# A change to a kernel

A Trainium2 kernel in Tile for eight cores. Each change is traced through the code before it is run; then its result is given, and at the end why.

## The inputs

From the reference program:

~~~python
D_MODEL = 1024
BATCH = 1
SEQ = 256
DEPTH = 1
CHUNK = 64
N_META = 16
META_PAD = CHUNK - N_META
D_MIX = D_MODEL
GLA_HEADS = 4
GLA_VAL = D_MIX // 2
GLA_DV = GLA_VAL // GLA_HEADS
GLA_KEY = GLA_VAL // 2
GLA_DK = GLA_KEY // GLA_HEADS
GLA_GATE_RANK = 16
GLA_TAU = 16.0
SSD_INNER = D_MIX - GLA_VAL
SSD_HEADDIM = 64
SSD_HEADS = SSD_INNER // SSD_HEADDIM
SSD_GROUPS = 2
SSD_HEADS_PER_GROUP = SSD_HEADS // SSD_GROUPS
SSD_STATE = 128
SSD_CONV = 4
SSD_CONV_CH = SSD_INNER + 2 * SSD_GROUPS * SSD_STATE
IN_SPLITS = (GLA_KEY, GLA_KEY, GLA_VAL, GLA_VAL, GLA_GATE_RANK, SSD_INNER, SSD_CONV_CH, SSD_HEADS)
D_IN_PROJ = sum(IN_SPLITS)
N_EXPERTS = 32
TOP_K = 4
D_FF = D_MODEL
SWIGLU_LIMIT = 7.0
SWIGLU_ALPHA = 1.702
MOE_BLOCK = 256
DEEPNORM_ALPHA = (2.0 * DEPTH) ** 0.25
DEEPNORM_BETA = (8.0 * DEPTH) ** -0.25
LN_EPS = 1e-5
RMS_EPS = 1e-6
kernel_name = "hymba_gla_ssd_deepnorm_moe"
~~~

The reference program's inputs, by name, type and shape, before any split over the cores:

~~~text
x: bfloat16 [1, 256, 1024]
meta_tokens: bfloat16 [16, 1024]
ln_in_g: bfloat16 [1024]
ln_in_b: bfloat16 [1024]
w_in: bfloat16 [1, 1024, 3096]
gla_w_a2: bfloat16 [1, 16, 256]
gla_b_a: bfloat16 [1, 256]
gla_norm_g: bfloat16 [1, 512]
ssd_conv_w: bfloat16 [1, 4, 1024]
ssd_conv_b: bfloat16 [1, 1024]
ssd_dt_bias: bfloat16 [1, 8]
ssd_a_log: bfloat16 [1, 8]
ssd_d: bfloat16 [1, 8]
ssd_norm_g: bfloat16 [1, 512]
w_out: bfloat16 [1, 1024, 1024]
ln1_g: bfloat16 [1, 1024]
ln1_b: bfloat16 [1, 1024]
router_w: bfloat16 [1, 1024, 32]
router_b: bfloat16 [1, 32]
moe_w_gate: bfloat16 [1, 32, 1024, 1024]
moe_w_up: bfloat16 [1, 32, 1024, 1024]
moe_b_gate: bfloat16 [1, 32, 1024]
moe_b_up: bfloat16 [1, 32, 1024]
moe_w_down: bfloat16 [1, 32, 1024, 1024]
moe_b_down: bfloat16 [1, 32, 1024]
ln2_g: bfloat16 [1, 1024]
ln2_b: bfloat16 [1, 1024]
~~~

## The kernel

This version passes the check below. Parts that the changes do not touch are left out, as marked.

~~~python
from concourse import mybir, bass
from concourse.kernels.custom_comms.mesh import tile_mesh_allgather_device, tile_mesh_alltoall_device
M8 = ("core_a", "core_b", "hbm")
M4 = ("core_a", "core_b")
CAP = 64
XC = 128
ALPHA = 2.0 ** 0.25
DEPTH = 4
PARTS = ((0, 512, 64), (512, 256, 32), (768, 256, 32))
def input_shard_spec():
    e = (None, M8, None, None)
    b = (None, M8, None)
    return {
        "moe_w_gate": e, "moe_w_up": e, "moe_w_down": e,
        "moe_b_gate": b, "moe_b_up": b, "moe_b_down": b,
        "gla_w_a2": (None, None, M4), "gla_b_a": (None, M4),
        "ssd_dt_bias": (None, M8), "ssd_a_log": (None, M8), "ssd_d": (None, M8),
    }
def kernel(tc, ins, outs):
    nc = tc.nc
    dt = mybir.dt
    bf, f32 = dt.bfloat16, dt.float32
    AF = mybir.ActivationFunctionType
    OP = mybir.AluOpType
    AX = mybir.AxisListType
    RG = [list(range(8))]
    out = outs[0]
    V, A, PE, G = nc.vector, nc.scalar, nc.tensor, nc.gpsimd
# ... lines 29 to 33 left out
    with contextlib.ExitStack() as es:
        cp = es.enter_context(tc.sbuf_pool(name="cp", bufs=1))
# ... lines 36 to 38 left out
        wu = cp.tile([128, 512], bf, name="wu")
        V.memset(wu[:], 0.0)
        eps = cp.tile([128, 2], f32, name="eps")
        V.memset(eps[:, 0:1], 1e-5)
        V.memset(eps[:, 1:2], 1e-6)
        def rstd(o, v, e):
            A.activation(out=o, in_=v, func=AF.Sqrt, bias=e)
            V.reciprocal(out=o, in_=o)
        idb = cp.tile([128, 128], bf, name="idb")
        V.memset(idb[:], 1.0)
        G.affine_select(out=idb[:], in_=idb[:], pattern=[[-1, 128]], compare_op=OP.is_equal, fill=0.0, base=0, channel_multiplier=1)
        onesb = cp.tile([128, 128], bf, name="onesb")
        V.memset(onesb[:], 1.0)
        T = m1.tile([128, 128], f32, name="T")
        V.memset(T[:], 1.0)
        V.memset(T[64:128, 0:64], 0.0)
        G.affine_select(out=T[:], in_=T[:], pattern=[[-1, 128]], compare_op=OP.is_gt, fill=0.0, base=0, channel_multiplier=1)
        T0 = m1.tile([128, 128], f32, name="T0")
        G.affine_select(out=T0[:], in_=T[:], pattern=[[0, 128]], compare_op=OP.is_gt, fill=0.0, base=16, channel_multiplier=-1)
        IND = m1.tile([128, 2, 2], f32, name="IND")
# ... lines 59 to 61 left out
        G.affine_select(out=IND[:, 1, 0:1], in_=IND[:, 0, 0:1], pattern=[[0, 1]], compare_op=OP.is_gt, fill=0.0, base=16, channel_multiplier=-1)
        Ls = cp.tile([128, 128], bf, name="Ls")
        G.affine_select(out=Ls[:], in_=onesb[:], pattern=[[1, 128]], compare_op=OP.is_gt, fill=0.0, base=0, channel_multiplier=-1)
        onesr = m1.tile([128, 272], bf, name="onesr")
        V.memset(onesr[:], 1.0)
        a1 = m1.tile([17, 272], bf, name="a1")
        V.memset(a1[:], 1.0)
        jk0 = cp.tile([128, 2], f32, name="jk0")
        A.activation(out=jk0[:], in_=eps[:], func=AF.Sqrt)
        jkv = cp.tile([128, 8], f32, name="jkv")
# ... lines 72 to 74 left out
        def ps(shape, d, tag, bufs):
            return psA.tile(shape, d, name=f"ps_{tag}", tag=tag, bufs=bufs)
        def warm(n):
            for _ in range(n):
                p = psA.tile([128, 512], f32, name="ps_warm", tag="ms", bufs=2)
                PE.matmul(out=p[:], lhsT=wu[:, 0:128], rhs=wu[:], start=True, stop=True)
        warm(14)
        x = ins["x"][0]
        P0 = cp.tile([16, 128], bf, name="P0")
        P1 = cp.tile([48, 128], bf, name="P1")
        V.memset(P1[:], 0.0)
        xm = m1.tile([16, 1024], bf, name="xm")
        xt = [m1.tile([128, 1024], bf, name=f"xt{t}") for t in range(2)]
        for t in range(2):
            nc.sync.dma_start(out=xt[t][:], in_=x[t * 128:(t + 1) * 128, :])
        A.dma_start(out=xm[:], in_=ins["meta_tokens"][:, :])
        r8 = lambda n: ins[n][:].rearrange("(k p) -> k p", p=128)
        A.dma_start(out=P0[0:8, :], in_=r8("ln_in_g"))
        A.dma_start(out=P0[8:16, :], in_=r8("ln_in_b"))
        win = ins["w_in"][0].rearrange("(k p) c -> p k c", p=128)
        W = m1.tile([128, 8, 658], bf, name="W")
        cA, cK, cQ, cB, cC = 0, 16, 274, 402, 530
        pa, pc = pid // 2, pid // 4
        def wl(col, n, src):
            nc.sync.dma_start(out=W[:, :, col:col + n], in_=win[:, :, src])
        wl(cA, 16, slice(1536, 1552))
        wt = {}
        stream, small = [], []
        def wdma(o, i):
            d = nc.sync.dma_start(out=o, in_=i)
            if len(stream) >= DEPTH:
                tc.add_manual_dep(d.ins, stream[-DEPTH].ins.name, mybir.DependencyInfo(mybir.DependencyClass.Sync, mybir.DependencyReason.DATA), reason="bound the queue")
            stream.append(d)
            if small and len(stream) > 1:
                o, i = small.pop(0)
                nc.sync.dma_start(out=o, in_=i)
        gate0 = wp.tile([128, 8192], bf, name="wgate", tag="w")
# ... lines 112 to 121 left out
        wa = m1.tile([17, 64], bf, name="wa")
        nc.sync.dma_start(out=wa[0:16, :], in_=ins["gla_w_a2"][0])
        nc.sync.dma_start(out=wa[16:17, :], in_=ins["gla_b_a"][:, :])
        sc = cp.tile([128, 3], bf, name="sc")
        for i, n in enumerate(("ssd_dt_bias", "ssd_a_log", "ssd_d")):
            nc.sync.dma_start(out=sc[:, i:i + 1], in_=ins[n][:, :].broadcast_to([128, 1]))
        cw, cb = ins["ssd_conv_w"][0], ins["ssd_conv_b"]
        pcg = pidg // 4
        G.dma_start(out=P1[0:4, 64:128], in_=cw[:, ds(pidg * 64, 64)])
        G.dma_start(out=P1[4:8, :], in_=cw[:, ds(pcg * 128 + 512, 128)])
        G.dma_start(out=P1[8:12, :], in_=cw[:, ds(pcg * 128 + 768, 128)])
        G.dma_start(out=P1[12:13, 64:128], in_=cb[:, ds(pidg * 64, 64)])
        G.dma_start(out=P1[13:14, :], in_=cb[:, ds(pcg * 128 + 512, 128)])
        G.dma_start(out=P1[14:15, :], in_=cb[:, ds(pcg * 128 + 768, 128)])
        G.dma_start(out=P1[16:24, :], in_=ins["ln1_g"][0].rearrange("(k p) -> k p", p=128))
        G.dma_start(out=P1[24:32, :], in_=ins["ln1_b"][0].rearrange("(k p) -> k p", p=128))
        G.dma_start(out=P1[32:40, 0:64], in_=ins["gla_norm_g"][0].rearrange("(r p) -> r p", p=64))
        G.dma_start(out=P1[32:40, 64:128], in_=ins["ssd_norm_g"][0].rearrange("(r p) -> r p", p=64))
        G4 = cp.tile([8, 64], bf, name="G4")
        def wload(n, e):
            first = (n, e) == ("gate", 0)
            t_ = gate0 if first else wp.tile([128, 8192], bf, name=f"w{n}", tag="w")
            tv = t_[:].rearrange("p (k c) -> p k c", k=8)
            v = ins[f"moe_w_{n}"][0, e].rearrange("(k p) c -> p k c", p=128)
            for k in range(1 if first else 0, 8):
                wdma(tv[:, k, :], v[:, k, :])
            wt[n, e] = tv
        def dload(j, e0):
            c0, n, _ = PARTS[j]
            m = 1024 // n
            t_ = wp.tile([128, 8192], bf, name=f"wd{j}", tag="w")
            tv = t_[:].rearrange("p (e k c) -> p e k c", e=m, k=8)
            for e in range(m):
                v = ins["moe_w_down"][0, e0 + e].rearrange("(k p) c -> p k c", p=128)
                for k in range(0, 8, m):
                    wdma(tv[:, e, k:k + m, :], v[:, k:k + m, c0:c0 + n])
                wt["down", j, e0 + e] = tv[:, e]
        Wo = cp.tile([128, 8, 128], bf, name="Wo")
        wo = ins["w_out"][0]
        rwf = cp.tile([128, 8, 32], bf, name="rwf")
        gb8 = cp.tile([128, 2, 8], bf, name="gb8")
        rws = cp.tile([128, 33], bf, name="rws")
        rbb = cp.tile([128, 32], bf, name="rbb")
        Bg = cp.tile([64, 128], bf, name="Bg")
        Bd = cp.tile([128, 1024], bf, name="Bd")
        for i, v in enumerate((ins["ln_in_g"], ins["ln_in_b"], ins["ln1_g"], ins["ln1_b"])):
            v = v[:] if len(v.shape) == 1 else v[0]
            small.append((G4[2 * i:2 * i + 1, :], v[ds(pid * 64, 64)].unsqueeze(0)))
            small.append((G4[2 * i + 1:2 * i + 2, :].rearrange("o (h c) -> o h c", h=2), v[512:1024].rearrange("(h q) -> h q", h=2)[:, ds(pid * 32, 32)].unsqueeze(0)))
        for u in range(2):
            for c0, _, w in PARTS:
                lo = c0 // 8
                small.append((Wo[64 * u:64 * u + 64, :, lo:lo + w], wo[512 * u:512 * u + 512, ds(pid * w + c0, w)].rearrange("(r p) c -> p r c", p=64)))
        small.append((rwf[:], ins["router_w"][0].rearrange("(p k) e -> p k e", k=8)))
        small.append((gb8[:, 0, :], ins["ln1_g"][0].rearrange("(p k) -> p k", k=8)))
        small.append((gb8[:, 1, :], ins["ln1_b"][0].rearrange("(p k) -> p k", k=8)))
        for c0, _, w in PARTS:
            lo = c0 // 8
            small.append((rws[lo:lo + w, 0:32], ins["router_w"][0][ds(pid * w + c0, w), :]))
            small.append((rws[lo:lo + w, 32:33], ins["ln1_g"][0][ds(pid * w + c0, w)].unsqueeze(1)))
        small.append((rbb[:], ins["router_b"][:, :].broadcast_to([128, 32])))
        g2r = cp.tile([2, 1024], bf, name="g2r")
        for i, n in enumerate(("ln2_g", "ln2_b")):
            small.append((g2r[i:i + 1, :], ins[n][:, :]))
        for i, n in enumerate(("moe_b_gate", "moe_b_up")):
            small.append((Bg[32 * i:32 * i + 32, :], ins[n][0].rearrange("e (f p) -> (e f) p", p=128)))
        small.append((Bd[0:4, :], ins["moe_b_down"][0]))
        for e in range(4):
            wload("gate", e)
            wload("up", e)
        pp = ps([128, 16], bf, "tr", 2)
        PE.transpose(out=pp[:], in_=P0[:], identity=idb[0:16, 0:16])
        PT0 = cp.tile([128, 16], f32, name="PT0")
        V.tensor_copy(PT0[:], pp[:])
        GI, BI = 0, 8
        CX, CBI, G1, B1, NG = 0, 12, 16, 24, 32
        hT = m1.tile([128, 8, 272], bf, name="hT")
        mvs = m1.tile([128, 3, 2], f32, name="mvs")
        rsv = m1.tile([128, 3], f32, name="rsv")
        xns = []
        tiles = [(xt[0], 128, 16), (xt[1], 128, 144), (xm, 16, 0)]
        jm = m1.tile([16, 1024], bf, name="xn2")
        ms1 = m1.tile([16, 2], f32, name="ms1")
        A.activation(out=jm[:], in_=xm[:], func=AF.Copy, scale=1.0 / 1024, accum_out=mvs[0:16, 2, 0:1])
        nm0 = m1.tile([16, 1], f32, name="nm0")
        A.mul(out=nm0[:], in_=mvs[0:16, 2, 0:1], mul=-1.0)
        A.activation(out=jm[:], in_=xm[:], func=AF.Square, bias=nm0[:], accum_out=ms1[:, 0:1])
        A.activation(out=rsv[0:16, 2:3], in_=ms1[:, 0:1], func=AF.Sqrt, bias=eps[0:16, 0:1], scale=1.0 / 1024)
        for i in range(2):
            st = m1.tile([128, 2, 6], f32, name=f"st{i}")
            for j in range(2):
                V.bn_stats(out=st[:, j, :], in_=xt[i][:, j * 512:(j + 1) * 512])
            V.bn_aggr(out=mvs[:, i, :], in_=st[:])
            A.activation(out=rsv[:, i:i + 1], in_=mvs[:, i, 1:2], func=AF.Sqrt, bias=eps[:, 0:1])
        trs = [ps([128, 2, 272], bf, "pj", 4) for _ in range(4)]
        for i, (xx, n, c0) in enumerate(tiles):
            V.reciprocal(out=rsv[0:n, i:i + 1], in_=rsv[0:n, i:i + 1])
            xn = jm if i == 2 else m1.tile([n, 1024], bf, name=f"xn{i}")
            V.tensor_scalar(out=xn[:], in0=xx[:], scalar1=mvs[0:n, i, 0:1], scalar2=rsv[0:n, i:i + 1], op0=OP.subtract, op1=OP.mult)
            for k in range(8):
                PE.transpose(out=trs[k // 2][:, k % 2, c0:c0 + n], in_=xn[:, k * 128:(k + 1) * 128], identity=idb[0:n, 0:n])
            warm(2)
        for k in range(8):
            if (k // 2) % 2:
# ... lines 226 to 228 left out
        def proj_cm(lo, m):
            p = ps([128, 272], f32, "pj", 4)
            for k in range(8):
                PE.matmul(out=p[0:m, :], lhsT=W[:, k, lo:lo + m], rhs=hT[:, k, :], start=(k == 0), stop=(k == 7))
            return p
        pa1 = proj_cm(cA, 16)
        V.tensor_copy(a1[0:16, :], pa1[0:16, :])
        pp1 = ps([128, 48], bf, "tr", 2)
        PE.transpose(out=pp1[:], in_=P1[:], identity=idb[0:48, 0:48])
        PT = cp.tile([128, 48], f32, name="PT")
        V.tensor_copy(PT[:], pp1[:])
        PTh = m1.tile([128, 16], f32, name="PTh")
        V.tensor_scalar(out=PTh[:], in0=PT[:, 0:16], scalar1=0.5, scalar2=None, op0=OP.mult)
        diag = m1.tile([128, 15, 128], bf, name="diag")
# ... lines 243 to 246 left out
        for t in range(3):
            p = ps([128, 257], f32, "pj", 4)
            for k in range(8):
                PE.matmul(out=p[:], lhsT=hT[:, k, win_c[t]:win_c[t] + 128], rhs=W[:, k, cK:cK + 257], start=(k == 0), stop=(k == 7))
            tm.append(p)
        pg = ps([128, 3, 64], f32, "ms", 2)
        for t in range(3):
            PE.matmul(out=pg[:, t, :], lhsT=a1[:, win_c[t]:win_c[t] + 128], rhs=wa[:], start=True, stop=True)
        SP_ = m1.tile([128, 3, 65], f32, name="SP_")
        kv = m1.tile([128, 3, 128], bf, name="kv")
        hx = m1.tile([128, 2, 128], f32, name="hx")
# ... lines 258 to 263 left out
        ea = m1.tile([128, 1], f32, name="ea")
# ... lines 265 to 267 left out
        d128 = m1.tile([128, 3, 128], f32, name="d128")
        V.tensor_copy(d128[:], SP_[:, :, 64:65].broadcast_to([128, 3, 128]))
        psf = ps([128, 3, 65], f32, "ms", 2)
        for t in range(3):
            PE.matmul(out=psf[:, t, :], lhsT=(T if t else T0)[:], rhs=SP_[:, t, :], start=True, stop=True)
        ptot = ps([128, 12], f32, "ms", 2)
        for t in range(3):
            ind = IND[:, 0 if t else 1, :]
            PE.matmul(out=ptot[0:64, 2 * t:2 * t + 2], lhsT=SP_[:, t, 0:64], rhs=ind, start=True, stop=True)
            PE.matmul(out=ptot[:, 6 + 2 * t:8 + 2 * t], lhsT=d128[:, t, :], rhs=ind, start=True, stop=True)
        esf = m1.tile([128, 3, 65], f32, name="esf")
        A.activation(out=esf[:, :, 0:64], in_=psf[:, :, 0:64], func=AF.Exp, scale=-1.0 / 16)
        A.activation(out=esf[:, :, 64:65], in_=psf[:, :, 64:65], func=AF.Exp, scale=ea[:])
        etg = m1.tile([64, 6], f32, name="etg")
        A.activation(out=etg[:], in_=ptot[0:64, 0:6], func=AF.Exp, scale=-1.0 / 16)
        ets = m1.tile([128, 6], f32, name="ets")
        A.activation(out=ets[:], in_=ptot[:, 6:12], func=AF.Exp, scale=ea[:])
        kd = m1.tile([128, 3, 64], bf, name="kd")
        V.tensor_tensor(out=kd[:], in0=kv[:, :, 0:64], in1=esf[:, :, 0:64], op=OP.mult)
        wd_ = m1.tile([128, 3], f32, name="wd_")
        V.tensor_tensor(out=wd_[:], in0=SP_[:, :, 64], in1=esf[:, :, 64], op=OP.mult)
        iof = m1.tile([128, XC], f32, name="iof")
        G.iota(iof[:], pattern=[[1, XC]], base=1, channel_multiplier=0, allow_small_or_imprecise_dtypes=True)
        iot = cp.tile([128, XC], bf, name="iot")
        G.tensor_copy(iot[:], iof[:])
        idf = cp.tile([128, 128], f32, name="idf")
        G.tensor_copy(idf[:], idb[:])
        E4 = cp.tile([128, 4, CAP], bf, name="E4")
        G.memset(E4[:], 2.0)
        G.affine_select(out=E4[:], in_=E4[:], pattern=[[-1, 4], [0, CAP]], compare_op=OP.is_equal, fill=0.0, base=0, channel_multiplier=1)
        D8 = cp.tile([8, 8, 64], bf, name="D8")
        G.memset(D8[:], 1.0)
        G.affine_select(out=D8[:], in_=D8[:], pattern=[[-1, 8], [0, 64]], compare_op=OP.is_equal, fill=0.0, base=0, channel_multiplier=1)
        Wos = Wo
        for r in range(8):
            G.tensor_scalar(out=Wos[:, r, :], in0=Wo[:, r, :], scalar1=PT[:, NG + r:NG + r + 1], scalar2=None, op0=OP.mult)
        ups = []
        qT = m1.tile([64, 272], bf, name="qT")
        for g, (lo, nm) in enumerate(((cQ, "x"), (cB, "b"), (cC, "c"))):
            p = proj_cm(lo, 128)
            up = m1.tile([128, 275], bf, name=f"up{nm}")
            V.memset(up[:, 0:3], 0.0)
            if g == 1:
                A.copy(out=up[:, 3:275], in_=p[:])
            else:
                V.tensor_copy(up[:, 3:275], p[:])
            if g == 0:
                V.tensor_scalar(out=qT[:], in0=up[0:64, 3:275], scalar1=0.125, scalar2=None, op0=OP.mult)
            ups.append(up)
        cvs = []
        for g in range(3):
            p = ps([128, 272], f32, "pj", 4)
            for j in range(4):
                PE.matmul(out=p[:], lhsT=diag[:, 4 * g + j, :], rhs=ups[g][:, j:j + 272], start=(j == 0), stop=False)
            PE.matmul(out=p[:], lhsT=diag[:, 12 + g, :], rhs=onesr[:], start=False, stop=True)
            th = m1.tile([128, 272], f32, name=f"th{g}", tag="th", bufs=2)
            A.activation(out=th[:], in_=p[:], func=AF.Tanh)
            cv = m1.tile([128, 272], bf, name=f"cv{g}")
            V.scalar_tensor_tensor(out=cv[:], in0=th[:], scalar=1.0, in1=p[:], op0=OP.add, op1=OP.mult)
            cvs.append(cv)
        thz = m1.tile([128, 2, 128], f32, name="thz")
        A.activation(out=thz[:], in_=hx[:], func=AF.Tanh)
        sl = m1.tile([128, 2, 128], f32, name="sl")
        V.scalar_tensor_tensor(out=sl[:], in0=thz[:], scalar=1.0, in1=hx[:], op0=OP.add, op1=OP.mult)
        gm = m1.tile([8, 8, 64], bf, name="gm")
        G.tensor_tensor(out=gm[:], in0=D8[:], in1=G4[:].unsqueeze(1).broadcast_to([8, 8, 64]), op=OP.mult)
        pgs = ps([128, 512], f32, "ms", 2)
        PE.matmul(out=pgs[:], lhsT=onesb[0:8, :], rhs=gm[:].rearrange("p j c -> p (j c)"), start=True, stop=True)
        gsl = cp.tile([128, 4, 128], f32, name="gsl")
        A.mul(out=gsl[:].rearrange("p j c -> p (j c)"), in_=pgs[:], mul=ALPHA)
        ahs = cp.tile([128, 2, 128], f32, name="ahs")
        for t in range(2):
            for c0, _, w in PARTS:
                G.tensor_scalar(out=ahs[:, t, c0 // 8:c0 // 8 + w], in0=xt[t][:, ds(pidg * w + c0, w)], scalar1=mvs[:, t, 0:1], scalar2=rsv[:, t:t + 1], op0=OP.subtract, op1=OP.mult)
        G.tensor_tensor(out=ahs[:], in0=ahs[:], in1=gsl[:, 0:1, :].broadcast_to([128, 2, 128]), op=OP.mult)
        G.tensor_tensor(out=ahs[:], in0=ahs[:], in1=gsl[:, 1:2, :].broadcast_to([128, 2, 128]), op=OP.add)
        grw = cp.tile([128, 32], f32, name="grw")
        G.tensor_tensor(out=grw[:], in0=rws[:, 0:32], in1=rws[:, 32:33].broadcast_to([128, 32]), op=OP.mult)
        onesf = cp.tile([128, 128], f32, name="onesf")
        G.memset(onesf[:], 1.0)
        grf = cp.tile([128, 8, 64], f32, name="grf")
        for i in range(2):
            G.tensor_tensor(out=grf[:, :, 32 * i:32 * i + 32], in0=rwf[:], in1=gb8[:, i, :].unsqueeze(2).broadcast_to([128, 8, 32]), op=OP.mult)
        ptr = ps([128, 3, 192], bf, "tr", 2)
        for t in range(3):
            PE.transpose(out=ptr[:, t, 0:128], in_=cvs[1][:, win_c[t]:win_c[t] + 128], identity=idb[:])
            PE.transpose(out=ptr[:, t, 128:192], in_=cvs[0][64:128, win_c[t]:win_c[t] + 128], identity=idb[64:128, 64:128])
        btm = m1.tile([128, 3, 128], bf, name="btm")
        A.copy(out=btm[:], in_=ptr[:, :, 0:128])
        xw = m1.tile([128, 3, 64], bf, name="xw")
        for t in range(3):
            V.tensor_scalar(out=xw[:, t, :], in0=ptr[:, t, 128:192], scalar1=wd_[:, t:t + 1], scalar2=None, op0=OP.mult)
        xsD = m1.tile([128, 2, 64], f32, name="xsD")
        V.tensor_scalar(out=xsD[:], in0=ptr[:, 1:3, 128:192], scalar1=sc[:, 2:3], scalar2=None, op0=OP.mult)
        UA = ps([128, 3, 128], f32, "pj", 4)
        UB = ps([128, 2, 128], f32, "pj", 4)
        chunks = [(0, 0, 16, UA, 0), (1, 0, 64, UA, 1), (1, 64, 64, UB, 0), (2, 0, 64, UA, 2), (2, 64, 64, UB, 1)]
        for (t, r0, n, U, s) in chunks:
            PE.matmul(out=U[:, s, 0:64], lhsT=btm[r0:r0 + n, t, :], rhs=xw[r0:r0 + n, t, :], start=True, stop=True)
            PE.matmul(out=U[0:64, s, 64:128], lhsT=kd[r0:r0 + n, t, :], rhs=kv[r0:r0 + n, t, 64:128], start=True, stop=True)
        Ss = m1.tile([128, 5, 64], f32, name="Ss")
        Sg = m1.tile([64, 5, 64], f32, name="Sg")
        Ssb = m1.tile([128, 5, 64], bf, name="Ssb")
        Sgb = m1.tile([64, 5, 64], bf, name="Sgb")
        Y = ps([128, 2, 128], f32, "ms", 2)
        V.tensor_copy(Ss[:, 0, :], UA[:, 0, 0:64])
        V.tensor_copy(Sg[:, 0, :], UA[0:64, 0, 64:128])
        for c in range(1, 5):
# ... lines 376 to 378 left out
            V.scalar_tensor_tensor(out=Sg[:, c, :], in0=Sg[:, c - 1, :], scalar=etg[:, ti:ti + 1], in1=U[0:64, s, 64:128], op0=OP.mult, op1=OP.add)
            A.copy(out=Ssb[:, c, :], in_=Ss[:, c, :])
            A.copy(out=Sgb[:, c, :], in_=Sg[:, c, :])
            tok = 16 + (c - 1) * 64
            PE.matmul(out=Y[r0:r0 + 64, t - 1, 64:128], lhsT=cvs[2][:, tok:tok + 64], rhs=Ssb[:, c, :], start=True, stop=True)
            PE.matmul(out=Y[r0:r0 + 64, t - 1, 0:64], lhsT=qT[:, tok:tok + 64], rhs=Sgb[:, c, :], start=True, stop=True)
        y1 = m1.tile([128, 2, 64], f32, name="y1")
        V.tensor_tensor(out=y1[:], in0=Y[:, :, 64:128], in1=xsD[:], op=OP.add)
        V.tensor_tensor(out=y1[:], in0=y1[:], in1=sl[:, :, 64:128], op=OP.mult)
        mix = m1.tile([128, 2, 128], bf, name="mix")
        V.tensor_tensor(out=mix[:, :, 0:64], in0=Y[:, :, 0:64], in1=sl[:, :, 0:64], op=OP.mult)
        ss = m1.tile([128, 2, 2], f32, name="ss")
        jk = m1.tile([128, 64], f32, name="jk")
        for t in range(2):
            A.activation(out=jk[:], in_=Y[:, t, 0:64], func=AF.Square, scale=128 ** -0.5, accum_out=ss[:, t, 0:1])
            A.activation(out=jk[:], in_=y1[:, t, :], func=AF.Square, scale=256 ** -0.5, accum_out=ss[:, t, 1:2])
        A.copy(out=mix[:, :, 64:128], in_=y1[:])
        pm = ps([128, 256], bf, "tr", 2)
        for t in range(2):
            pm_i = PE.transpose(out=pm[:, t * 128:(t + 1) * 128], in_=mix[:, t, :], identity=idb[:])
        pay1 = m1.tile([128, 132], f32, name="pay1")
        pv_i = V.tensor_copy(pay1[:, 0:128].bitcast(bf), pm[:])
        pa_i = A.copy(out=pay1[:, 128:132], in_=ss[:].rearrange("p t w -> p (t w)"))
        A1 = cp.tile([128, 8, 132], f32, name="A1")
        tile_mesh_allgather_device(tc, A1[:], pay1[:], "R p f -> S p R f", replica_groups=RG)
        with tc.issue_after(pv_i.ins), tc.issue_after(pa_i.ins), tc.issue_after(pm_i.ins):
            jk2 = cp.tile([128, 4], f32, name="jk2")
            A.activation(out=jk2[:], in_=ss[:].rearrange("p t w -> p (t w)"), func=AF.Sqrt)
            warm(8)
        m1_cm.__exit__(None, None, None)
        mp = es.enter_context(tc.sbuf_pool(name="mp", bufs=1, reuse_waits="tile"))
        m2_cm = tc.sbuf_pool(name="m2", bufs=1, reuse_waits="tile")
        m2 = m2_cm.__enter__()
        A1b = A1[:].bitcast(bf)
        ssA = A1[:, :, 128:132]
        rr = m2.tile([128, 2, 6], f32, name="rr")
# ... lines 415 to 418 left out
        rstd(rr[:], rr[:], eps[:, 1:2])
        PSs = ps([128, 2, 2, 128], f32, "ms", 2)
        z1 = mp.tile([128, 2, 128], f32, name="z1")
        PGs = [ps([128, 4, 128], f32, "pj", 4) for _ in range(2)]
        for t in range(2):
            for r in range(8):
                h, u, g, v = r // 2, r % 2, r // 4, r % 4
                PE.matmul(out=PGs[t][:, h, :], lhsT=A1b[0:64, r, t * 128:(t + 1) * 128], rhs=Wos[0:64, r, :], start=(u == 0), stop=(u == 1))
                PSs_i = PE.matmul(out=PSs[:, t, g, :], lhsT=A1b[64:128, r, t * 128:(t + 1) * 128], rhs=Wos[64:128, r, :], start=(v == 0), stop=(v == 3))
        with tc.issue_after(PSs_i.ins):
            pgb = ps([128, 64], f32, "pj", 4)
            for k in range(8):
                PE.matmul(out=pgb[:], lhsT=onesf[:], rhs=grf[:, k, :], start=(k == 0), stop=(k == 7))
            GB = cp.tile([128, 2, 32], f32, name="GB")
            A.copy(out=GB[:].rearrange("p i e -> p (i e)"), in_=pgb[:])
            warm(4)
        def zs(t, h):
            return PGs[t][:, h, :] if h < 4 else PSs[:, t, h - 4, :]
        pay2 = m2.tile([128, 76], f32, name="pay2")
        zt = m2.tile([128, 3, 128], f32, name="zt")
        for h in range(3):
            A.mul(out=zt[:, h, :], in_=zs(1, h), mul=rr[:, 1, h:h + 1])
        for h in range(2):
            G.tensor_tensor(out=zt[:, 0, :], in0=zt[:, 0, :], in1=zt[:, h + 1, :], op=OP.add)
        zc = m2.tile([128, 2, 128], f32, name="zc")
# ... lines 444 to 456 left out
        pay2z = m2.tile([128, 128], f32, name="pay2z")
        G.tensor_copy(pay2z[:].bitcast(bf), z1[:].rearrange("p t c -> p (t c)"))
        A2z = m2.tile([128, 8, 128], f32, name="A2z")
        tile_mesh_allgather_device(tc, A2z[:], pay2z[:], "R p f -> S p R f", replica_groups=RG, stream="z")
        z1T = m2.tile([128, 256], f32, name="z1T")
        pl = ps([128, 64], f32, "ms", 2)
        for t in range(2):
            pz = ps([128, 128], f32, "tr", 2)
            PE.transpose(out=pz[:], in_=z1[:, t, :], identity=idf[:])
            A.copy(out=z1T[:, t * 128:(t + 1) * 128], in_=pz[:])
        for t in range(2):
            PE.matmul(out=pl[:, 32 * t:32 * t + 32], lhsT=z1T[:, t * 128:(t + 1) * 128], rhs=grw[:], start=True, stop=True)
        pl_i = V.tensor_copy(pay2[:, 12:76], pl[:])
        A2 = m2.tile([128, 8, 76], f32, name="A2")
        tile_mesh_allgather_device(tc, A2[:], pay2[:], "R p f -> S p R f", replica_groups=RG, stream="l")
        with tc.issue_after(pl_i.ins):
            V.tensor_tensor(out=GB[:, 1, :], in0=GB[:, 1, :], in1=rbb[:], op=OP.add)
            ptb = ps([128, 64], bf, "tr", 2)
            PE.transpose(out=ptb[:], in_=Bg[:], identity=idb[0:64, 0:64])
            BT = mp.tile([128, 64], f32, name="BT")
            A.copy(out=BT[:], in_=ptb[:])
            g2 = mp.tile([128, 2, 1024], bf, name="g2")
            for i in range(2):
                for j in range(2):
                    p = ps([128, 512], f32, "pj", 4)
                    PE.matmul(out=p[:], lhsT=E4[0:2, i, 0:1].broadcast_to([2, 128]), rhs=g2r[:, 512 * j:512 * j + 512], start=True, stop=True)
                    A.mul(out=g2[:, i, 512 * j:512 * j + 512], in_=p[:], mul=0.5)
            warm(14)
            fb = mp.tile([128, 2, 1024], bf, name="fb")
            G.memset(fb[:], 0.0)
        A2b = A2z[:].bitcast(bf)
        mv1 = mp.tile([128, 2, 2], f32, name="mv1")
        for t in range(2):
            ag_i = V.bn_aggr(out=mv1[:, t, :], in_=A2[:, :, 6 * t:6 * t + 6])
        rs1 = mp.tile([128, 2], f32, name="rs1")
        rstd(rs1[:], mv1[:, :, 1], eps[:, 0:1])
        nm1 = m2.tile([128, 2], f32, name="nm1")
        with tc.issue_after(ag_i.ins):
            V.tensor_scalar(out=nm1[:], in0=mv1[:, :, 0], scalar1=-1.0, scalar2=None, op0=OP.mult)
        Lsum = m2.tile([128, 64], f32, name="Lsum")
        with tc.issue_after(ag_i.ins):
            warm(8)
            V.tensor_reduce(out=Lsum[:], in_=A2[:, :, 12:76].rearrange("p r e -> p e r"), axis=AX.X, op=OP.add)
        nb1 = m2.tile([128, 2], f32, name="nb1")
        V.tensor_tensor(out=nb1[:], in0=nm1[:], in1=rs1[:], op=OP.mult)
        xh = mp.tile([128, 2, 1024], bf, name="xh")
# ... lines 503 to 505 left out
        lg = mp.tile([128, 2, 32], f32, name="lg")
        mx = mp.tile([128, 2, 8], f32, name="mx")
        nmx = mp.tile([128, 2], f32, name="nmx")
        ex = mp.tile([128, 2, 32], f32, name="ex")
        em = mp.tile([128, 2, 32], f32, name="em")
        mk = mp.tile([128, 2, 32], f32, name="mk")
        sm = mp.tile([128, 2], f32, name="sm")
        for t in range(2):
            V.scalar_tensor_tensor(out=lg[:, t, :], in0=GB[:, 0, :], scalar=nm1[:, t:t + 1], in1=Lsum[:, 32 * t:32 * t + 32], op0=OP.mult, op1=OP.add)
            V.scalar_tensor_tensor(out=lg[:, t, :], in0=lg[:, t, :], scalar=rs1[:, t:t + 1], in1=GB[:, 1, :], op0=OP.mult, op1=OP.add)
            V.max(out=mx[:, t, :], in_=lg[:, t, :])
        m4 = m2.tile([128, 2, 4], bf, name="m4")
        for t in range(2):
            V.tensor_scalar(out=m4[:, t, :], in0=lg[:, t, ds(pidv * 4, 4)], scalar1=mx[:, t, 3:4], scalar2=None, op0=OP.is_ge)
        pps = ps([128, 3, 4], f32, "ms", 2)
        PE.matmul(out=pps[:, 0, :], lhsT=Ls[:], rhs=m4[:, 0, :], start=True, stop=True)
        PE.matmul(out=pps[:, 1, :], lhsT=onesb[:], rhs=m4[:, 0, :], start=True, stop=False)
        PE.matmul(out=pps[:, 1, :], lhsT=Ls[:], rhs=m4[:, 1, :], start=False, stop=True)
        for t in range(2):
            PE.matmul(out=pps[:, 2, :], lhsT=onesb[:], rhs=m4[:, t, :], start=(t == 0), stop=(t == 1))
        pos = mp.tile([128, 2, 4], f32, name="pos")
        V.scalar_tensor_tensor(out=pos[:], in0=pps[:, 0:2, :], scalar=1.0, in1=m4[:], op0=OP.add, op1=OP.mult)
        S = mp.tile([128, 2, 4, CAP], bf, name="S")
        XT = mp.tile([128, 8, 4, CAP], bf, name="XT")
        for t in range(2):
            s_i = V.tensor_tensor(out=S[:, t], in0=iot[:, 0:CAP].unsqueeze(1).broadcast_to([128, 4, CAP]), in1=pos[:, t, :].unsqueeze(2).broadcast_to([128, 4, CAP]), op=OP.is_equal)
        cmx = m2.tile([128, 1], f32, name="cmx")
        V.tensor_reduce(out=cmx[:], in_=pps[:, 2, :], axis=AX.X, op=OP.max)
        cmi = mp.tile([128, 5], dt.int32, name="cmi")
        V.tensor_copy(cmi[:, 0:1], cmx[:])
        V.tensor_copy(cmi[:, 1:5], pps[:, 2, :])
        def evict(dst, src, D, on_act):
            if on_act:
                return A.activation(out=dst, in_=src, func=AF.Identity, bias=PT[:, B1 + D:B1 + D + 1], scale=PT[:, G1 + D:G1 + D + 1])
            return V.tensor_scalar(out=dst, in0=src, scalar1=PT[:, G1 + D:G1 + D + 1], scalar2=PT[:, B1 + D:B1 + D + 1], op0=OP.mult, op1=OP.add)
        for d in range(8):
            px = ps([128, 4 * CAP], f32, "pj", 4)
            for t in range(2):
                PE.matmul(out=px[:], lhsT=xh[:, t, d * 128:(d + 1) * 128], rhs=S[:, t].rearrange("p e c -> p (e c)"), start=(t == 0), stop=(t == 1))
# ... lines 545 to 549 left out
        def swiglu(pool, shape, pg, pu, hid, e, f0):
            def bias(i):
                c = 32 * i + 8 * e + f0
                return BT[:, c:c + shape[1]].unsqueeze(2).broadcast_to(shape)
            av = pool.tile(shape, f32, name="av")
            V.scalar_tensor_tensor(out=av[:], in0=pg[:], scalar=1.0, in1=bias(0), op0=OP.mult, op1=OP.add)
            V.tensor_scalar(out=av[:], in0=av[:], scalar1=7.0, scalar2=None, op0=OP.min)
            th = pool.tile(shape, f32, name="th_")
            A.activation(out=th[:], in_=av[:], func=AF.Tanh, scale=0.851)
            uv = pool.tile(shape, f32, name="uv")
# ... lines 560 to 563 left out
        def spill(fx, e, off):
            px2 = fx.tile([128, 2], f32, name="px2")
            V.tensor_scalar(out=px2[:], in0=pos[:, :, e], scalar1=float(off), scalar2=None, op0=OP.subtract)
            Sx = fx.tile([128, 2, XC], bf, name="Sx")
            SGx = fx.tile([128, 2, XC], bf, name="SGx")
            GTx = fx.tile([128, 2, 128], bf, name="GTx")
            ptx = psB.tile([128, 2, 128], bf, name="fptg", tag="py", bufs=2)
# ... lines 571 to 575 left out
            XTx = fx.tile([128, 8, XC], bf, name="XTx")
            for d in range(8):
                px = psB.tile([128, XC], f32, name="fpx", tag="py", bufs=2)
# ... lines 579 to 581 left out
            hx_ = fx.tile([128, 8, XC], bf, name="hidx")
            for h in range(2):
                pr = []
                for i, n in enumerate(("gate", "up")):
                    p = psB.tile([128, 4, XC], f32, name=f"fp{i}", tag=f"pgu{i}")
                    for q in range(2):
                        w_ = fx.tile([128, 8, 256], bf, name="fw", bufs=2)
                        G.dma_start(out=w_[:], in_=ins[f"moe_w_{n}"][0, e].rearrange("(k p) c -> p k c", p=128)[:, :, 512 * h + 256 * q:512 * h + 256 * q + 256])
                        for f in range(2):
                            for k in range(8):
                                PE.matmul(out=p[:, 2 * q + f, :], lhsT=w_[:, k, f * 128:(f + 1) * 128], rhs=XTx[:, k, :], start=(k == 0), stop=(k == 7))
                    pr.append(p)
                swiglu(fx, [128, 4, XC], pr[0], pr[1], hx_[:, 4 * h:4 * h + 4, :], e, 4 * h)
            for h in range(2):
                py = psB.tile([128, 512], f32, name="fpy", tag="pgu0")
                for q in range(2):
                    w_ = fx.tile([128, 4, 512], bf, name="fwd", tag="fw", bufs=2)
                    G.dma_start(out=w_[:], in_=ins["moe_w_down"][0, e].rearrange("(k p) c -> p k c", p=128)[:, 4 * q:4 * q + 4, 512 * h:512 * h + 512])
                    for f in range(4):
                        PE.matmul(out=py[:], lhsT=hx_[:, 4 * q + f, :], rhs=w_[:, f, :], start=(q == 0 and f == 0), stop=(q == 1 and f == 3))
                yb = fx.tile([128, 512], bf, name="fyb")
                V.tensor_copy(yb[:], py[:])
                for t in range(2):
                    pc_ = psB.tile([128, 512], f32, name="fpc", tag="py", bufs=2)
                    PE.matmul(out=pc_[:], lhsT=GTx[:, t, :], rhs=yb[:], start=True, stop=True)
                    fv = fb[:, t, 512 * h:512 * h + 512]
                    V.tensor_tensor(out=fv, in0=pc_[:], in1=fv, op=OP.add)
        ep = es.enter_context(tc.sbuf_pool(name="ep", bufs=1, reuse_waits="tile"))
        psB = es.enter_context(tc.psum_pool(name="psB", bufs=1, reuse_waits="tile"))
        acc = [[psB.tile([128, PARTS[j][1]], f32, name=f"acc{j}{t}") for t in range(2)] for j in range(2)]
        g4 = mp.tile([128, 2, 4], f32, name="g4")
        GT = mp.tile([128, 4, 2, 128], bf, name="GT")
        SG = mp.tile([128, 4, 2, 2, CAP], bf, name="SG")
        ah1 = mp.tile([128, 2, 128], f32, name="ah1")
        G4T = mp.tile([4, 2, 128], bf, name="G4T")
        g4b = mp.tile([128, 2, 4], bf, name="g4b")
        def gates():
# ... lines 619 to 629 left out
            V.tensor_copy(g4[:], em[:, :, ds(pidv * 4, 4)])
            V.tensor_tensor(out=g4[:], in0=g4[:], in1=sm[:].unsqueeze(2).broadcast_to([128, 2, 4]), op=OP.mult)
            V.tensor_scalar(out=g4b[:], in0=g4[:], scalar1=2.0, scalar2=None, op0=OP.mult)
            ptf = psB.tile([4, 2, 128], bf, name="ptf", tag="py", bufs=2)
            for t in range(2):
                PE.transpose(out=ptf[:, t, :], in_=g4b[:, t, :], identity=idb[:])
            A.copy(out=G4T[:], in_=ptf[:])
            ptg = psB.tile([128, 8, 128], bf, name="ptg", tag="py", bufs=2)
            for e in range(4):
                for t in range(2):
                    V.tensor_scalar(out=SG[:, e, t], in0=S[:, t, e, :].unsqueeze(1).broadcast_to([128, 2, CAP]), scalar1=g4[:, t, e:e + 1], scalar2=None, op0=OP.mult)
                    PE.transpose(out=ptg[:, 2 * e + t, :], in_=SG[:, e, t].rearrange("p u c -> p (u c)"), identity=idb[:])
            A.copy(out=GT[:].rearrange("p e t c -> p (e t) c"), in_=ptg[:])
            for t in range(2):
                G.tensor_scalar(out=ah1[:, t, :], in0=z1[:, t, :], scalar1=mv1[:, t, 0:1], scalar2=rs1[:, t:t + 1], op0=OP.subtract, op1=OP.mult)
            G.tensor_tensor(out=ah1[:], in0=ah1[:], in1=gsl[:, 2:3, :].broadcast_to([128, 2, 128]), op=OP.mult)
            G.tensor_tensor(out=ah1[:], in0=ah1[:], in1=gsl[:, 3:4, :].broadcast_to([128, 2, 128]), op=OP.add)
        hids = [ep.tile([128, 8, CAP], bf, name=f"hid{e}") for e in range(4)]
        sw_cm = tc.sbuf_pool(name="sw", bufs=1, reuse_waits="tile")
        sw = sw_cm.__enter__()
        todo = [(0, 0), (0, 2), (1, 0), (2, 0)]
        for e in range(4):
            pr = []
            for i, n in enumerate(("gate", "up")):
                p = psB.tile([128, 8, CAP], f32, name=f"pgu{i}")
                for k in range(8):
                    for f in range(8):
                        PE.matmul(out=p[:, f, :], lhsT=wt[n, e][:, k, f * 128:(f + 1) * 128], rhs=XT[:, k, e, :], start=(k == 0 and f == 0), stop=(f == 7 and k == 7))
                pr.append(p)
                if e < 2:
                    dload(*todo.pop(0))
# ... lines 661 to 664 left out
        def cs(j):
            return slice(PARTS[j][0], PARTS[j][0] + PARTS[j][1])
        def begin(j):
            for t in range(2):
                PE.matmul(out=acc[j][t][:], lhsT=G4T[:, t, :], rhs=Bd[0:4, cs(j)], start=True, stop=False)
        def spilled(j):
            for t in range(2):
                PE.matmul(out=acc[j][t][:], lhsT=idb[:], rhs=fb[:, t, cs(j)], start=False, stop=False)
# ... lines 673 to 686 left out
        z2 = tp.tile([128, 2, 128], f32, name="z2")
        ag = []
        def down(j, e):
            w = wt["down", j, e]
            n = PARTS[j][1]
            yb = tp.tile([128, n], bf, name="yb", bufs=2)
            py = []
            for i in range(n // 256):
                own = (i, e % 2) if j == 0 else (e // 2, e % 2)
                if own[1]:
                    py.append(psB.tile([128, 256], f32, name="pyh", tag=f"pgu{own[0]}"))
                else:
                    py.append(psB.tile([128, 256], f32, name="pyh", tag="py", bufs=2))
# ... lines 700 to 703 left out
            for i in range(n // 256):
                if (i if j == 0 else e) % 2:
                    A.copy(out=yb[:, 256 * i:256 * i + 256], in_=py[i][:])
                else:
                    V.tensor_copy(yb[:, 256 * i:256 * i + 256], py[i][:])
            def combine():
                for t in range(2):
                    PE.matmul(out=acc[j][t][:], lhsT=GT[:, e, t, :], rhs=yb[:], start=False, stop=(e == 3))
            return combine
        def exchange(j):
            w = PARTS[j][2]
            pay3 = tp.tile([128, 8, 2, w], bf, name=f"pay3{j}")
            A.copy(out=pay3[:, :, 0, :], in_=acc[j][0][:].rearrange("p (r c) -> p r c", r=8))
            V.tensor_copy(pay3[:, :, 1, :], acc[j][1][:].rearrange("p (r c) -> p r c", r=8))
            A3 = tp.tile([128, 8, 2 * w], bf, name=f"A3{j}")
            tile_mesh_alltoall_device(tc, A3[:], pay3[:].rearrange("p r t c -> p r (t c)"), replica_groups=RG, stream=(None, "l", "z")[j])
            return A3
        def residual(j, A3):
            w = PARTS[j][2]
            lo = PARTS[j][0] // 8
            pf = psB.tile([128, 2, w], f32, name="pf", tag="pgu0")
# ... lines 725 to 729 left out
            pay = tp.tile([128, n], f32, name=f"pay4{j}")
# ... lines 731 to 734 left out
            A4 = tp.tile([128, 8, n], f32, name=f"A4{j}")
# ... lines 736 to 738 left out
        def downs(j, es_, c):
            for e in es_:
                n = down(j, e)
                if c:
                    c()
                c = n
            return c
        downs(0, range(4), None)()
        A3 = exchange(0)
        for j in (1, 2):
            if j == 2:
                acc.append([psB.tile([128, 256], f32, name=f"acc2{t}", tag=f"acc0{t}") for t in range(2)])
# ... lines 751 to 757 left out
        jk3 = tp.tile([128, 2], f32, name="jk3")
        A.activation(out=jk3[:], in_=hids[3][:, 7, 0:2], func=AF.Sqrt, scale=0.0)
        for _ in range(10):
            p = psB.tile([128, 512], f32, name="pwm", tag="py", bufs=2)
            PE.matmul(out=p[:], lhsT=wu[:, 0:128], rhs=wu[:], start=True, stop=True)
        pf_i = residual(2, A3)
        with tc.issue_after(pf_i.ins):
            for _ in range(14):
                p = psB.tile([128, 512], f32, name="pwm", tag="py", bufs=2)
                PE.matmul(out=p[:], lhsT=wu[:, 0:128], rhs=wu[:], start=True, stop=True)
        def zin(j, t):
            w = PARTS[j][2]
            return ag[j][:, :, 0:w].bitcast(bf)[:, :, t * w:(t + 1) * w]
        def zv(x, j):
            return x[:, cs(j)].rearrange("p (r c) -> p r c", r=8)
        zg = tp.tile([128, 1024], bf, name="zg")
        nbo = tp.tile([128, 2], bf, name="nbo")
        V.memset(nbo[:], 1.0)
        mv4 = tp.tile([128, 2, 2], f32, name="mv4")
        rs4 = tp.tile([128, 2], f32, name="rs4")
# ... lines 778 to 783 left out
        dg = tp.tile([128, 128], bf, name="dg")
        V.tensor_scalar(out=dg[:], in0=idb[:], scalar1=rs4[:, 1:2], scalar2=None, op0=OP.mult)
        ptn = psB.tile([2, 128], bf, name="ptn", tag="py", bufs=2)
        PE.transpose(out=ptn[:], in_=nbo[:], identity=idb[:])
        nT = tp.tile([2, 128], bf, name="nT")
        A.copy(out=nT[:], in_=ptn[:])
        zo = tp.tile([128, 2, 1024], bf, name="zo")
        for h in range(2):
            c_ = slice(512 * h, 512 * h + 512)
            p = psB.tile([128, 512], f32, name="pzo", tag=f"pgu{h}")
# ... lines 794 to 806 left out
~~~

## The check

Each version is built for the chip and then run in the instruction-level simulator with its race detector on. The run must end, and the outputs must be finite and agree with the reference within bounds. A version can fail by a data race, a semaphore race, a deadlock, NaN or inf, wrong values, a read of memory that it has not written, or a refusal by the build. The simulator fills memory that was never written with NaN and refuses most reads of bytes that still belong to an earlier tile. Tile gives a tile its slot at its first write; tiles of one tag take their slots in the order in which the code first writes them, while other ready work may be reordered; a deadlock over slots is found when the kernel is built. The race detector takes semaphore waits and drains, with what follows from them, as order. Queue order serves between TensorE's matmuls and transposes, except in the row-tile case below; on another engine it does not order a compute instruction's write after an earlier compute instruction's read, whatever the distance. It also counts as data races, when nothing orders them, two engines on one PSUM bank and 32-partition quadrant, reads included; two matmuls from different row tiles of one tiling mode into one bank and quadrant; and two Pool instructions in which different Q7 cores both read or both write the same 16 partitions, the cores being counted from each operand's start partition. A wait on an engine's compute instruction covers its earlier compute instructions. Most reads of SBUF or PSUM bytes last written under another tensor's name are refused, padding included.

## Change 1, to the kernel above

~~~diff
--- before.py
+++ after.py
@@ -164,25 +164,25 @@
         rbb = cp.tile([128, 32], bf, name="rbb")
         Bg = cp.tile([64, 128], bf, name="Bg")
         Bd = cp.tile([128, 1024], bf, name="Bd")
+        small.append((rwf[:], ins["router_w"][0].rearrange("(p k) e -> p k e", k=8)))
+        small.append((gb8[:, 0, :], ins["ln1_g"][0].rearrange("(p k) -> p k", k=8)))
+        small.append((gb8[:, 1, :], ins["ln1_b"][0].rearrange("(p k) -> p k", k=8)))
         for i, v in enumerate((ins["ln_in_g"], ins["ln_in_b"], ins["ln1_g"], ins["ln1_b"])):
             v = v[:] if len(v.shape) == 1 else v[0]
             small.append((G4[2 * i:2 * i + 1, :], v[ds(pid * 64, 64)].unsqueeze(0)))
             small.append((G4[2 * i + 1:2 * i + 2, :].rearrange("o (h c) -> o h c", h=2), v[512:1024].rearrange("(h q) -> h q", h=2)[:, ds(pid * 32, 32)].unsqueeze(0)))
+        g2r = cp.tile([2, 1024], bf, name="g2r")
+        for i, n in enumerate(("ln2_g", "ln2_b")):
+            small.append((g2r[i:i + 1, :], ins[n][:, :]))
         for u in range(2):
             for c0, _, w in PARTS:
                 lo = c0 // 8
                 small.append((Wo[64 * u:64 * u + 64, :, lo:lo + w], wo[512 * u:512 * u + 512, ds(pid * w + c0, w)].rearrange("(r p) c -> p r c", p=64)))
-        small.append((rwf[:], ins["router_w"][0].rearrange("(p k) e -> p k e", k=8)))
-        small.append((gb8[:, 0, :], ins["ln1_g"][0].rearrange("(p k) -> p k", k=8)))
-        small.append((gb8[:, 1, :], ins["ln1_b"][0].rearrange("(p k) -> p k", k=8)))
         for c0, _, w in PARTS:
             lo = c0 // 8
             small.append((rws[lo:lo + w, 0:32], ins["router_w"][0][ds(pid * w + c0, w), :]))
             small.append((rws[lo:lo + w, 32:33], ins["ln1_g"][0][ds(pid * w + c0, w)].unsqueeze(1)))
         small.append((rbb[:], ins["router_b"][:, :].broadcast_to([128, 32])))
-        g2r = cp.tile([2, 1024], bf, name="g2r")
-        for i, n in enumerate(("ln2_g", "ln2_b")):
-            small.append((g2r[i:i + 1, :], ins[n][:, :]))
         for i, n in enumerate(("moe_b_gate", "moe_b_up")):
             small.append((Bg[32 * i:32 * i + 32, :], ins[n][0].rearrange("e (f p) -> (e f) p", p=128)))
         small.append((Bd[0:4, :], ins["moe_b_down"][0]))
@@ -298,6 +298,12 @@
         D8 = cp.tile([8, 8, 64], bf, name="D8")
         G.memset(D8[:], 1.0)
         G.affine_select(out=D8[:], in_=D8[:], pattern=[[-1, 8], [0, 64]], compare_op=OP.is_equal, fill=0.0, base=0, channel_multiplier=1)
+        grf = xt[0][:].bitcast(f32).rearrange("p (k c) -> p k c", k=8)
+        for i in range(2):
+            G.tensor_tensor(out=grf[:, :, 32 * i:32 * i + 32], in0=rwf[:], in1=gb8[:, i, :].unsqueeze(2).broadcast_to([128, 8, 32]), op=OP.mult)
+        grh = xt[1][:].rearrange("p (i k c) -> p i k c", i=2, k=8)
+        G.tensor_copy(grh[:, 0], grf)
+        G.tensor_tensor(out=grh[:, 1], in0=grf, in1=grh[:, 0], op=OP.subtract)
         Wos = Wo
         for r in range(8):
             G.tensor_scalar(out=Wos[:, r, :], in0=Wo[:, r, :], scalar1=PT[:, NG + r:NG + r + 1], scalar2=None, op0=OP.mult)
@@ -343,15 +349,11 @@
         G.tensor_tensor(out=ahs[:], in0=ahs[:], in1=gsl[:, 1:2, :].broadcast_to([128, 2, 128]), op=OP.add)
         grw = cp.tile([128, 32], f32, name="grw")
         G.tensor_tensor(out=grw[:], in0=rws[:, 0:32], in1=rws[:, 32:33].broadcast_to([128, 32]), op=OP.mult)
-        onesf = cp.tile([128, 128], f32, name="onesf")
-        G.memset(onesf[:], 1.0)
-        grf = cp.tile([128, 8, 64], f32, name="grf")
-        for i in range(2):
-            G.tensor_tensor(out=grf[:, :, 32 * i:32 * i + 32], in0=rwf[:], in1=gb8[:, i, :].unsqueeze(2).broadcast_to([128, 8, 32]), op=OP.mult)
         ptr = ps([128, 3, 192], bf, "tr", 2)
         for t in range(3):
             PE.transpose(out=ptr[:, t, 0:128], in_=cvs[1][:, win_c[t]:win_c[t] + 128], identity=idb[:])
             PE.transpose(out=ptr[:, t, 128:192], in_=cvs[0][64:128, win_c[t]:win_c[t] + 128], identity=idb[64:128, 64:128])
+        warm(3)
         btm = m1.tile([128, 3, 128], bf, name="btm")
         A.copy(out=btm[:], in_=ptr[:, :, 0:128])
         xw = m1.tile([128, 3, 64], bf, name="xw")
@@ -365,6 +367,7 @@
         for (t, r0, n, U, s) in chunks:
             PE.matmul(out=U[:, s, 0:64], lhsT=btm[r0:r0 + n, t, :], rhs=xw[r0:r0 + n, t, :], start=True, stop=True)
             PE.matmul(out=U[0:64, s, 64:128], lhsT=kd[r0:r0 + n, t, :], rhs=kv[r0:r0 + n, t, 64:128], start=True, stop=True)
+        warm(3)
         Ss = m1.tile([128, 5, 64], f32, name="Ss")
         Sg = m1.tile([64, 5, 64], f32, name="Sg")
         Ssb = m1.tile([128, 5, 64], bf, name="Ssb")
@@ -381,7 +384,14 @@
             A.copy(out=Sgb[:, c, :], in_=Sg[:, c, :])
             tok = 16 + (c - 1) * 64
             PE.matmul(out=Y[r0:r0 + 64, t - 1, 64:128], lhsT=cvs[2][:, tok:tok + 64], rhs=Ssb[:, c, :], start=True, stop=True)
+            if c < 4:
+                warm(1)
             PE.matmul(out=Y[r0:r0 + 64, t - 1, 0:64], lhsT=qT[:, tok:tok + 64], rhs=Sgb[:, c, :], start=True, stop=True)
+        pgb = ps([128, 64], f32, "tr", 2)
+        for i in range(2):
+            for k in range(8):
+                PE.matmul(out=pgb[:], lhsT=onesb[:], rhs=grh[:, i, k, :], start=(i == 0 and k == 0), stop=(i == 1 and k == 7))
+        GB = cp.tile([128, 2, 32], f32, name="GB")
         y1 = m1.tile([128, 2, 64], f32, name="y1")
         V.tensor_tensor(out=y1[:], in0=Y[:, :, 64:128], in1=xsD[:], op=OP.add)
         V.tensor_tensor(out=y1[:], in0=y1[:], in1=sl[:, :, 64:128], op=OP.mult)
@@ -404,7 +414,14 @@
         with tc.issue_after(pv_i.ins), tc.issue_after(pa_i.ins), tc.issue_after(pm_i.ins):
             jk2 = cp.tile([128, 4], f32, name="jk2")
             A.activation(out=jk2[:], in_=ss[:].rearrange("p t w -> p (t w)"), func=AF.Sqrt)
-            warm(8)
+            A.copy(out=GB[:].rearrange("p i e -> p (i e)"), in_=pgb[:])
+            g2 = cp.tile([128, 2, 1024], bf, name="g2")
+            for i in range(2):
+                for j in range(2):
+                    p = ps([128, 512], f32, "pj", 4)
+                    PE.matmul(out=p[:], lhsT=E4[0:2, i, 0:1].broadcast_to([2, 128]), rhs=g2r[:, 512 * j:512 * j + 512], start=True, stop=True)
+                    A.mul(out=g2[:, i, 512 * j:512 * j + 512], in_=p[:], mul=0.5)
+            warm(4)
         m1_cm.__exit__(None, None, None)
         mp = es.enter_context(tc.sbuf_pool(name="mp", bufs=1, reuse_waits="tile"))
         m2_cm = tc.sbuf_pool(name="m2", bufs=1, reuse_waits="tile")
@@ -426,12 +443,7 @@
                 PE.matmul(out=PGs[t][:, h, :], lhsT=A1b[0:64, r, t * 128:(t + 1) * 128], rhs=Wos[0:64, r, :], start=(u == 0), stop=(u == 1))
                 PSs_i = PE.matmul(out=PSs[:, t, g, :], lhsT=A1b[64:128, r, t * 128:(t + 1) * 128], rhs=Wos[64:128, r, :], start=(v == 0), stop=(v == 3))
         with tc.issue_after(PSs_i.ins):
-            pgb = ps([128, 64], f32, "pj", 4)
-            for k in range(8):
-                PE.matmul(out=pgb[:], lhsT=onesf[:], rhs=grf[:, k, :], start=(k == 0), stop=(k == 7))
-            GB = cp.tile([128, 2, 32], f32, name="GB")
-            A.copy(out=GB[:].rearrange("p i e -> p (i e)"), in_=pgb[:])
-            warm(4)
+            warm(6)
         def zs(t, h):
             return PGs[t][:, h, :] if h < 4 else PSs[:, t, h - 4, :]
         pay2 = m2.tile([128, 76], f32, name="pay2")
@@ -475,13 +487,7 @@
             PE.transpose(out=ptb[:], in_=Bg[:], identity=idb[0:64, 0:64])
             BT = mp.tile([128, 64], f32, name="BT")
             A.copy(out=BT[:], in_=ptb[:])
-            g2 = mp.tile([128, 2, 1024], bf, name="g2")
-            for i in range(2):
-                for j in range(2):
-                    p = ps([128, 512], f32, "pj", 4)
-                    PE.matmul(out=p[:], lhsT=E4[0:2, i, 0:1].broadcast_to([2, 128]), rhs=g2r[:, 512 * j:512 * j + 512], start=True, stop=True)
-                    A.mul(out=g2[:, i, 512 * j:512 * j + 512], in_=p[:], mul=0.5)
-            warm(14)
+            warm(20)
             fb = mp.tile([128, 2, 1024], bf, name="fb")
             G.memset(fb[:], 0.0)
         A2b = A2z[:].bitcast(bf)
~~~

### Trace

1. Hunks in order.
 - `small` list: the `rwf`/`gb8` entries move to the front and `g2r` moves before `Wo`. Only DMA order on the sync queue changes.
 - After `D8`: `grf` becomes `xt[0][:].bitcast(f32)` viewed as [128, 8, 64], and `grh` becomes `xt[1]` viewed as [128, 2, 8, 64]. Four GpSimd instructions write them.
 - After `grw`: `onesf`, the old `grf` tile and its two multiplies go.
 - `warm(3)` is added after the transposes into `ptr` and again after the chunk matmuls. `warm(1)` is added for c = 1, 2, 3 inside the state loop (tag `ms`).
 - `pgb` moves to tag `tr`, with 16 bf16 matmuls. `GB` is declared there.
 - After the first allgather: the `GB` copy, the `g2` build (now in `cp`, tag `pj`) and `warm(4)`.
 - The `PSs_i` block keeps only `warm(6)`. The later block loses `g2` and has `warm(20)`.

2. Small list. It holds 3 + 8 + 2 + 6 + 6 + 1 + 2 + 1 = 29 entries, the same count as before. One is popped per `wdma` once `len(stream) > 1`, and the printed `wload` loops issue 7 + 7·8 = 63 calls, so all 29 are emitted inside them. That is ahead of the new GpSimd reads of `rwf` and `gb8` in program order, so Tile puts the DMA waits on those reads. `g2r` is declared before its appends. This place closes.

3. Shapes of the new views. `xt[0]` is [128, 1024] bf16, which is 2048 bytes per partition, or 512 fp32 = 8 × 64. `grh` needs 2·8·64 = 1024 bf16, exactly `xt[1]`. All operands are in SBUF, start at partition 0 and are legal for GpSimd. The views keep the names `xt0` and `xt1`, so the name rule is met. Each Q7 core stays on its own 16 partitions, and each successive operation starts at partition 0, so no two cores share partitions.

4. Earlier readers of `xt`. `V.bn_stats(... in_=xt[i]...)` and `V.tensor_scalar(out=xn[:], in0=xx[:], ...)` come before the new writes in the code. Tile tracks the write-after-read across engines and inserts the wait. That direction closes.

5. Later readers of `xt`. Does anything still need the input after it is overwritten? The unchanged code below has
 `G.tensor_scalar(out=ahs[:, t, c0 // 8:c0 // 8 + w], in0=xt[t][:, ds(pidg * w + c0, w)], scalar1=mvs[:, t, 0:1], scalar2=rsv[:, t:t + 1], op0=OP.subtract, op1=OP.mult)`.
 This stands after `gsl`, which stands after the convolutions and `Wos`. All of those come after the new block beside `D8`. The diff does not move it: the third hunk's context still begins with the `ahs` line that adds `gsl[:, 1:2, :]`.

6. Run it with numbers for core 0.
 - t = 0, c0 = 0, w = 64: reads `xt[0][:, 0:64]` as bf16. Those 128 bytes now hold the 32 fp32 values `grf[:, 0, 0:32]`, so even columns are low halves and odd columns are high halves of router products.
 - t = 0, c0 = 512, w = 32: reads fp32 words 256 to 271, which is `grf[:, 4, 0:16]`.
 - t = 1, c0 = 0: reads `grh[:, 0, 0, 0:64]`, the bf16-rounded router products.
 - t = 1, c0 = 768, w = 32: reads flat column 768 = `grh[:, 1, 4, 0:32]`, rounding residues.
 None of these is a token value.

7. Could scheduling save it? Tile records a read-after-write from the new writes to the `ahs` read, so program order is kept on every schedule. The accesses are ordered, so this is not a race. The bytes were written under the same tensor name, so nothing is refused either. The wrong data is read cleanly.

8. Where it goes. `ahs` is scaled by `gsl[:, 0]`, which carries `ALPHA`, and shifted by `gsl[:, 1]`. It is the normalised input for the DeepNorm residual. Its consumer lies in the left-out lines (444 to 456 are hidden). Even so, the kernel computes it from `xt`, `mvs`, `rsv` and the `ln_in` gains, and no other printed line supplies that residual. A missing α·h term is of order one per element, so `z1`, the router logits and the output would all move.

9. Are the wrong values finite? For t = 1 they are ordinary small bf16 numbers. For t = 0 the high halves are ordinary too. A low half is fp32 bits 15 to 0. A product of two 8-bit significands fills at most 16 of 24 bits, so bits 7 to 0 are zero; read as bf16 the exponent's lowest bit is 0 and it cannot be 255. No NaN or inf is read directly. If `ln1_g` is one, the low halves are zero. If the gain is not a simple value, some low halves could read as huge numbers, whose squares could overflow in the statistics. The draw of `ln1_g` is not printed, so inf is possible but not established.

10. PSUM tags, briefly. `tr` goes `ptr`, `pgb`, `pm`, then the two `pz`. `pgb` is freed by the `GB` copy, which depends on nothing that needs a third `tr` slot. In `ms`, `Y` holds one slot over the loop and each `warm(1)` tile has no reader, so the other slot comes back after its matmul. `UA` and `UB` are consumed before `g2` needs `pj`. No cycle shows.

11. `pgb` accumulation. It is one group of 16 matmuls, with `start` at i = 0, k = 0 and `stop` at i = 1, k = 7, in its own bank. The Trainium skill's PSUM page states that the first matmul's flag clears the bits over the whole 2 KiB bank. No other group shares this bank, so the sum of high and residue parts is right. `onesb` and `grh` are both bf16.

12. Space. `cp` gains 4096 (`g2`) and loses 512 + 2048; `mp` loses 4096. The net 1536 bytes beside `m1` is small, and the total cannot be formed. `g2` is written before any later read under that name.

13. Weighing. The fault of step 5 holds on every schedule: the residual is formed from router weights instead of the input. It should raise no error of ordering, slots or names, and should show as outputs that disagree with the reference. Overflow to inf, which depends on the drawn gains, is the second possibility.

Verdict before the run: it gives wrong values (chance of passing: 3 in 100).

### Result

The version produced NaN or inf.

~~~text
concourse.bass_interp.WorkerFailure: Worker process crashed during simulation: 2 (exit code 1), 3 (exit code 1), 7 (exit code 1)
Worker 2 raised bass_rust.NonfiniteError: pay2_819 has 128 nonfinite elements, 1.3157894736842104%
(The other workers' errors are in this exception's `raised`, and on stderr.)
~~~

## Why change 1 failed

Another version passed the same check. Against the failing version:

~~~diff
--- before.py
+++ after.py
@@ -217,6 +217,7 @@
         for i, (xx, n, c0) in enumerate(tiles):
             V.reciprocal(out=rsv[0:n, i:i + 1], in_=rsv[0:n, i:i + 1])
             xn = jm if i == 2 else m1.tile([n, 1024], bf, name=f"xn{i}")
+            xns.append(xn)
             V.tensor_scalar(out=xn[:], in0=xx[:], scalar1=mvs[0:n, i, 0:1], scalar2=rsv[0:n, i:i + 1], op0=OP.subtract, op1=OP.mult)
             for k in range(8):
                 PE.transpose(out=trs[k // 2][:, k % 2, c0:c0 + n], in_=xn[:, k * 128:(k + 1) * 128], identity=idb[0:n, 0:n])
@@ -298,10 +299,10 @@
         D8 = cp.tile([8, 8, 64], bf, name="D8")
         G.memset(D8[:], 1.0)
         G.affine_select(out=D8[:], in_=D8[:], pattern=[[-1, 8], [0, 64]], compare_op=OP.is_equal, fill=0.0, base=0, channel_multiplier=1)
-        grf = xt[0][:].bitcast(f32).rearrange("p (k c) -> p k c", k=8)
+        grf = xns[0][:].bitcast(f32).rearrange("p (k c) -> p k c", k=8)
         for i in range(2):
             G.tensor_tensor(out=grf[:, :, 32 * i:32 * i + 32], in0=rwf[:], in1=gb8[:, i, :].unsqueeze(2).broadcast_to([128, 8, 32]), op=OP.mult)
-        grh = xt[1][:].rearrange("p (i k c) -> p i k c", i=2, k=8)
+        grh = xns[1][:].rearrange("p (i k c) -> p i k c", i=2, k=8)
         G.tensor_copy(grh[:, 0], grf)
         G.tensor_tensor(out=grh[:, 1], in0=grf, in1=grh[:, 0], op=OP.subtract)
         Wos = Wo
~~~

The new block makes `grf = xt[0][:].bitcast(f32)` and `grh = xt[1][:]`, and GpSimd writes router products there. Later `G.tensor_scalar(out=ahs[:, t, ...], in0=xt[t][:, ds(pidg * w + c0, w)], ...)` still reads those tiles as bf16 tokens. Tile orders the read after the writes, so it cleanly reads wrong bytes.

For t = 0 each fp32 word is read as two bf16 values, the low half in the even column. A bf16 by bf16 product leaves bits 7 to 0 zero, so a low half can be ±2^(E-127) with E even, up to 254. From 2^64 upward its fp32 square overflows.

`pay2` holds 128 × 76 = 9728 elements, and 128 of them are 1.3158 %: one full column fits. Likely it is the statistic of the even elements' squared deviations for t = 0. The lines that write the first twelve columns are left out, so the message does not name it.

The repair's `xns.append(xn)` and the views on `xns[0]` and `xns[1]` leave `xt` intact. The `xn` tiles have no later printed use than their transposes. This cures the fault. A chip would be harmed: the printed code orders the `ahs` read after the overwrite, so its residual would be wrong too (not run).

The trace in hindsight. The cause was reached in steps 5 to 7; the outcome was misjudged in steps 9 and 13. Step 9 correctly found that bits 7 to 0 are zero, then stopped at "No NaN or inf is read directly" and left overflow as "possible but not established". It did not carry the range on: seven free exponent bits, bits 14 to 8, give even exponents up to 254, and a quarter of those encodings (192 to 254, 32 of 128) square past fp32. Each core reads 64 low halves per partition for t = 0 (32 + 16 + 16), so with gains or biases that are not simple values an overflow in every partition was to be expected. Step 9 also weighed `ln1_g` alone, and its "If `ln1_g` is one, the low halves are zero" is false in general: `grf[:, :, 32:64]` holds products with `ln1_b`. For t = 0, core 0, which step 6 chose, reads only gain products, but core 2 reads bias products at c0 = 512 and 768 (`grf[:, 4, 32:48]` and `grf[:, 6, 32:48]`).

Step 13 then put wrong values first because the misread was certain. The check also fails a version by NaN or inf, and this run stopped at `pay2`, before any comparison of outputs. `A2[:, :, 6 * t:6 * t + 6]` feeding `bn_aggr` showed that `pay2` carries such statistics. The recount of steps 2, 3, 6 and 12 agrees.

To carry over. When a change reuses an input tile as scratch through a `bitcast`, look for every later reader of that tile. If one remains, work out the range of the reinterpreted halves through the next squaring before choosing between wrong values and inf.
